# A change to a kernel

A Trainium2 kernel in Tile for eight cores. Each change is traced through the code before it is run; then its result is given, and at the end why.

## The inputs

From the reference program:

~~~python
D_MODEL = 1024
BATCH = 1
SEQ = 256
DEPTH = 1
ATT_HEADS = 8
ATT_HEAD_DIM = 64
ATT_WIDTH = ATT_HEADS * ATT_HEAD_DIM
MOBA_BLOCK = 256
MOBA_TOPK = 3
MOBA_QCHUNK = 32
HGRN_HEADS = 4
HGRN_EXPAND = 128
HGRN_VDIM = 128
HGRN_KEY_WIDTH = HGRN_HEADS * HGRN_EXPAND
HGRN_WIDTH = HGRN_HEADS * HGRN_VDIM
HGRN_CHUNK = 64
CONV_CH = 512
CONV_WIDTH = 31
N_BRANCH = 3
IN_COLS = 3 * ATT_WIDTH + 2 * HGRN_KEY_WIDTH + 2 * HGRN_WIDTH + 2 * CONV_CH + N_BRANCH * D_MODEL
N_GROUPS = 4
EXPERTS_PER_GROUP = 8
N_EXPERTS = N_GROUPS * EXPERTS_PER_GROUP
EXPERT_TOPK = 2
EXPERT_FF = 512
RMS_EPS = 1e-6
LN_EPS = 1e-5
NEG_INF = -1e30
kernel_name = 'hybrid_moba_hgrn2_conformer_hmoe'
_drawn_inputs = setup_float32
def setup_float32(seed: int = 0) -> dict:
    key = jax.random.key(0)
    ks = jax.random.split(key, 23)
    L, D = DEPTH, D_MODEL
    def nrm(k, shape, scale):
        return jax.random.normal(k, shape, jnp.float32) * scale
    return {
        'x': nrm(ks[0], (BATCH, SEQ, D), 1.0),
        'mix_norm_g': 1.0 + nrm(ks[1], (L, D), 0.02),
        'w_in': nrm(ks[2], (L, D, IN_COLS), D ** -0.5),
        'b_gate': nrm(ks[3], (L, N_BRANCH * D), 0.02),
        'q_norm_g': 1.0 + nrm(ks[4], (L, ATT_HEAD_DIM), 0.02),
        'k_norm_g': 1.0 + nrm(ks[5], (L, ATT_HEAD_DIM), 0.02),
        'lb_logits': nrm(ks[6], (L, HGRN_KEY_WIDTH), 0.1),
        'hgrn_norm_g': 1.0 + nrm(ks[7], (L, HGRN_VDIM), 0.02),
        'conv_w': nrm(ks[8], (L, CONV_WIDTH, CONV_CH), CONV_WIDTH ** -0.5),
        'conv_b': nrm(ks[9], (L, CONV_CH), 0.02),
        'conv_ln_g': 1.0 + nrm(ks[10], (L, CONV_CH), 0.02),
        'conv_ln_b': nrm(ks[11], (L, CONV_CH), 0.02),
        'w_att_o': nrm(ks[12], (L, ATT_WIDTH, D), ATT_WIDTH ** -0.5),
        'w_hgrn_o': nrm(ks[13], (L, HGRN_WIDTH, D), HGRN_WIDTH ** -0.5),
        'w_conv_o': nrm(ks[14], (L, CONV_CH, D), CONV_CH ** -0.5),
        'w_out': nrm(ks[15], (L, D, D), D ** -0.5),
        'ffn_norm_g': 1.0 + nrm(ks[16], (L, D), 0.02),
        'w_coarse': nrm(ks[17], (L, D, N_GROUPS), D ** -0.5),
        'b_coarse': nrm(ks[18], (L, N_GROUPS), 0.01),
        'w_fine': nrm(ks[19], (L, D, N_EXPERTS), D ** -0.5),
        'b_fine': nrm(ks[20], (L, N_EXPERTS), 0.01),
        'w_exp_in': nrm(ks[21], (L, N_EXPERTS, D, 2 * EXPERT_FF), D ** -0.5),
        'w_exp_out': nrm(ks[22], (L, N_EXPERTS, EXPERT_FF, D), EXPERT_FF ** -0.5),
    }
def setup_float32(seed=0):
    import zlib
    import numpy as np
    out = dict(_drawn_inputs(seed))
    spreads = {}
    factors = {'b_gate': 4.704,
     'q_norm_g': 11.907,
     'k_norm_g': 4.374,
     'hgrn_norm_g': 13.369,
     'conv_ln_b': 8.854,
     'b_coarse': 20.581,
     'b_fine': 10.177,
     'conv_b': 3.777,
     'conv_ln_g': 13.346,
     'ffn_norm_g': 4.197}
    for name, (base, spread) in spreads.items():
        noise = np.random.default_rng([zlib.crc32(name.encode()), seed]).standard_normal(out[name].shape)
        drawn = base * np.exp(spread * noise) if base else spread * noise
        out[name] = jnp.asarray(drawn.astype(out[name].dtype))
    for name, factor in factors.items():
        out[name] = (out[name] * factor).astype(out[name].dtype)
    return out
def setup_inputs():
    return {k: jnp.asarray(v).astype(jnp.bfloat16) for k, v in setup_float32(0).items()}
~~~

## The kernel

This version passes the check below. Parts that the changes do not touch are left out, as marked.

~~~python
import contextlib
import numpy as np
import ml_dtypes
from concourse import mybir
import concourse.bass as bass
X8 = ("core_a", "core_b", "hbm")
BF = mybir.dt.bfloat16
F16 = mybir.dt.float16
F32 = mybir.dt.float32
I32 = mybir.dt.int32
AF = mybir.ActivationFunctionType
OP = mybir.AluOpType
AX = mybir.AxisListType
G8 = [list(range(8))]
NQ = 4
QI = 128 // NQ
LEV = (64, 32, 16, 8, 4, 2, 1, 128)
def input_shard_spec():
    return {
        "w_exp_in": (None, X8, None, None),
        "w_exp_out": (None, X8, None, None),
        "w_att_o": (None, None, X8),
        "w_hgrn_o": (None, None, X8),
        "w_conv_o": (None, None, X8),
        "conv_w": (None, None, X8),
        "conv_b": (None, X8),
        "conv_ln_g": (None, X8),
        "conv_ln_b": (None, X8),
    }
def _tables():
    t = np.arange(128)
    cols = []
    for m in LEV[:7]:
        a = np.zeros((128, 128))
        for tt in range(128):
            b = tt // (2 * m)
            ref = b * 2 * m + m - 1
            if tt % (2 * m) >= m:
                a[ref + 1:tt + 1, tt] = 1
            else:
                a[tt + 1:ref + 1, tt] = 1
        cols.append(a)
    cols.append((t[:, None] > t[None, :]) * 1.0)
    cols.append((t[:, None] <= t[None, :]) * 1.0)
    masks = np.zeros((128, 6, 32))
    s = t % 32
    tt = np.arange(32)
    for i, m in enumerate((16, 8, 4, 2, 1)):
        masks[:, i] = ((s[:, None] // (2 * m) == tt[None] // (2 * m)) & (s[:, None] % (2 * m) < m) & (tt[None] % (2 * m) >= m))
    masks[:, 5] = s[:, None] == tt[None]
    cols.append(masks.reshape(128, 192))
    cols.append((t[:, None] < t[None, :]) * 1.0)
    cols.append(np.tile(np.arange(1, 65), (128, 1)))
    f16 = np.concatenate(cols, 1).astype(np.float16)
    eye = np.concatenate([np.eye(128), (t[:, None] % 64 == np.arange(64)[None]) * 1.0], 1).astype(np.float16)
    neg = np.where(t[None, :] > t[:, None], -1e30, 0.0).astype(ml_dtypes.bfloat16)
    return eye, f16, neg
class Ordered:
    def __init__(self, tc, eng):
        self.tc, self.eng, self.on = tc, eng, False
    def __getattr__(self, name):
        f = getattr(self.eng, name)
        def call(*a, **k):
            r = f(*a, **k)
            if self.on:
                self.tc.keep_in_program_order(r)
            return r
        return call
def kernel(tc, ins, outs):
    nc = tc.nc
    out = outs[0]
    V, S, T, P = (Ordered(tc, e) for e in (nc.vector, nc.scalar, nc.tensor, nc.gpsimd))
    def strict(on):
        V.on = S.on = T.on = P.on = on
    teye, tf16, tneg = _tables()
    ceye = nc.inline_tensor(teye, name="ceye")
    c16 = nc.inline_tensor(tf16, name="c16")
    cneg = nc.inline_tensor(tneg, name="cneg")
    sb_cm = tc.sbuf_pool(name="sb", bufs=1)
    ps_cm = tc.psum_pool(name="ps", bufs=7)
    pe_cm = tc.psum_pool(name="pe", bufs=1)
    with sb_cm as sb, ps_cm as ps, pe_cm as pe, contextlib.ExitStack() as stack:
        def bank(dt=F32, n=512, name="bank"):
            return ps.tile([128, n], dt, tag="bank", name=name)
        shared = dict(hq_z="jk0", sqk="jk1", rqk="h0", m0="jk1", m1="cb_z", m2="hg_z", hs="h0", aT="w_B",
                      SBm="cdiag", x2T="gh", x2q="ro", x2t="og", sg="w_ca", fin="w_C", part="xs", yx="E")
        def sbt(shape, dt, name):
            return sb.tile(shape, dt, tag=shared.get(name, name), name=name)
        S.preload_act_table_set("natural_log_exp_and_others")
        eyet = sbt([128, 192], F16, "eyet")
        nc.scalar.dma_start(out=eyet[:], in_=ceye[:, :])
        xs = sbt([128, 2, 1024], BF, "xs")
        for t in range(2):
            nc.sync.dma_start(out=xs[:, t], in_=ins["x"][0, 128 * t:128 * t + 128, :])
        k16 = sbt([128, tf16.shape[1]], F16, "k16")
        nc.sync.dma_start(out=k16[:], in_=c16[:, :])
        pall = nc.partition_id()
        pid = pv = ppid = pall
        ident = eyet[:, 0:128]
        eye64 = eyet[:, 128:192]
        w = ins["w_in"][0].rearrange("(k p) n -> p k n", p=128)
        wt = {}
        fifo = []
        def ld(out_, in_, depth=3.3):
            shp = list(out_.shape)
            run = shp[-1] * 2
            nb = int(np.prod(shp)) * 2
            us = nb / 330e3 * max(1.0, min(512.0 / run, 2.0))
            d = nc.sync.dma_start(out=out_, in_=in_)
            if us > 0.3:
                tot = us
                for dd, u in reversed(fifo):
                    tot += u
                    if tot > depth:
                        tc.add_manual_dep(d.ins, dd.ins.name, mybir.DependencyInfo(mybir.DependencyClass.Sync, mybir.DependencyReason.DATA), reason="queue depth")
                        break
                fifo.append((d, us))
            return d
        def wload(name, off, width):
            t_ = sbt([128, 8, width], BF, "w_" + name)
            ld(t_[:], w[:, :, bass.ds(off, width)], 5.0)
            wt[name] = t_
# ... lines 123 to 143 left out
        wh = sbt([128, 4, 128], BF, "wh")
        wout = sbt([128, 8, NQ, QI], BF, "wout")
        wr = sbt([128, 36], BF, "wr")
        brt = sbt([128, 36], BF, "brt")
        for g in range(3):
            ld(wgt[:, :, g, :], w[:, :, bass.ds(pid * 128 + 4608 + 1024 * g, 128)], 5.0)
        for src, dst, n, p in (("w_att_o", wat[:], 4, 128), ("w_conv_o", wcv[:], 8, 64), ("w_hgrn_o", wh[:], 4, 128)):
            ld(dst, ins[src][0].rearrange("(r p) n -> p r n", p=p))
        for q in range(NQ):
            ld(wout[:, :, q, :], ins["w_out"][0].rearrange("(k p) n -> p k n", p=128)[:, :, bass.ds(pid * QI + q * 8 * QI, QI)])
        we = sbt([128, 4, 8, 1024], BF, "we")
        wo = sbt([128, 4, 4, 1024], BF, "wo")
        for e in range(4):
            for q in range(NQ):
                for rr in range(2):
                    ld(we[QI * q:QI * q + QI, e, 4 * rr:4 * rr + 4], ins["w_exp_in"][0, e, q * 8 * QI:(q + 1) * 8 * QI, :].rearrange("(r i) n -> i r n", r=8)[:, 4 * rr:4 * rr + 4, :])
        QW = 8 * QI
        for q in range(NQ):
            for hlf in range(2):
                for e in (2 * hlf, 2 * hlf + 1):
                    ld(wo[:, e, :, QW * q:QW * q + QW], ins["w_exp_out"][0, e].rearrange("(f p) n -> p f n", p=128)[:, :, QW * q:QW * q + QW])
        lev = k16[:, 0:9 * 128].rearrange("p (l t) -> p l t", l=9)
        masks = k16[:, 1152:1344].rearrange("p (l t) -> p l t", l=6)
        tri = k16[:, 1344:1472]
        iota1 = k16[:, 1472:1536]
        ones16 = sbt([128, 128], F16, "ones16")
        V.memset(ones16[:], 1.0)
        wz = sbt([128, 512], BF, "wz")
        V.memset(wz[:], 0.0)
        wb = bank(name="wb")
        for i in range(8):
            T.matmul(wb[:], lhsT=wz[:, 0:128], rhs=wz[:], start=True, stop=True)
        eps6 = sbt([128, 1], F32, "eps6")
        V.memset(eps6[:], 1e-6)
        eps5 = sbt([128, 1], F32, "eps5")
        V.memset(eps5[:], 1e-5)
        blk = sbt([128, 128], F16, "blk")
        V.memset(blk[:], 0.0)
        V.memset(blk[0:64, 0:64], 1.0)
        V.memset(blk[64:128, 64:128], 1.0)
        ones32 = sbt([128, 1], F32, "ones32")
        V.memset(ones32[:], 1.0)
        P.on = True
        P.dma_start(out=rowc[:, 0:64], in_=ins["conv_w"][0, 0:31:2, :])
        P.dma_start(out=rowc[0:15, 64:128], in_=ins["conv_w"][0, 1:31:2, :])
        for g in range(3):
            n = ("conv_b", "conv_ln_g", "conv_ln_b")[g]
            P.dma_start(out=cpar[:, g, :], in_=ins[n][0:1, :].to_broadcast([128, 64]))
        imk = sbt([128, 8, 128], F16, "imk")
        V.memset(imk[:], 0.0)
        for li, m in enumerate(LEV[:7]):
            P.tensor_copy(imk[:, li].rearrange("p (n two m) -> p n two m", two=2, m=m)[:, :, 0, :], ident.rearrange("p (n two m) -> p n two m", two=2, m=m)[:, :, 0, :])
        P.tensor_copy(imk[:, 7], ident)
        P.dma_start(out=rowq[0:1, :].rearrange("o (a d) -> o a d", a=2), in_=ins["q_norm_g"][0:1, :].unsqueeze(1).to_broadcast([1, 2, 64]))
        P.dma_start(out=rowq[1:2, :].rearrange("o (a d) -> o a d", a=2), in_=ins["k_norm_g"][0:1, :].unsqueeze(1).to_broadcast([1, 2, 64]))
        ub = sbt([128, 288], F16, "ub")
        V.memset(ub[:], 0.0)
        def nosync(a, b):
            tc.add_manual_dep(a.ins, b.ins.name, mybir.DependencyInfo(mybir.DependencyClass.NoSync, mybir.DependencyReason.DATA), reason="order")
        cstg = sbt([128, 2, 8, 6], F32, "cstg")
        aga = sbt([128, 8, 256], F16, "aga")
        agc = sbt([64, 8, 256], F16, "agc")
        mT = sbt([128, 8, 256], F16, "mT")
        lga = sbt([128, 8, 74], F32, "lga")
        Hl = sbt([128, 8, 2, 128], F16, "Hl")
        rsb = sbt([128, NQ, 8, 2 * QI], BF, "rsb")
        fing = sbt([128, NQ, 2, 8, QI], BF, "fing")
        cc = stack.enter_context(tc.collective(replica_groups=G8, shared_outs=[cstg[:], aga[:], agc[:], mT[:], lga[:], Hl[:], rsb[:], fing[:]], sems=6 + 2 * NQ))
        free_sems = list(cc.sems)
        def bcast(out_, in_, **kw):
            recv = free_sems.pop(0)
            inc = cc.remote_dma_broadcast_einops(out_, in_, remote_sem=recv, **kw)
            cc.wait_inc(recv, inc, acquire=[out_])
        def warm(n):
            b = bank(name="wb")
            for i in range(n):
                T.matmul(b[:], lhsT=wz[:, 0:128], rhs=wz[:], start=True, stop=True)
        def rsqrt(dst, src, scale, eps, tmp=None):
            S.activation(tmp, src, AF.Ln, bias=eps[0:tmp.shape[0], :], scale=scale)
            S.activation(dst, tmp, AF.Exp, scale=-0.5)
        pay = sbt([128, 256], F16, "pay")
        payc = sbt([64, 256], F16, "payc")
# ... lines 226 to 231 left out
        rst = sbt([128, 2], F32, "rst")
        h0 = sbt([128, 2, 1024], F16, "h0")
        gc = sbt([128, 8], F32, "gc")
        hT = sbt([128, 8, 256], F16, "hT")
        strict(True)
        gcol = bank(name="gcol")
        T.matmul(gcol[:, 0:8], lhsT=rowg[:], rhs=ident[0:8, 0:8], start=True, stop=True)
        for i in range(5):
            T.matmul(wb[:], lhsT=wz[:, 0:128], rhs=wz[:], start=True, stop=True)
        for t in range(2):
            S.activation(jk0[:, t * 512:t * 512 + 512], xs[:, t, 0:512], AF.Square, accum_out=ss[:, t, 0:1])
            V.scalar_tensor_tensor(jk1[:, t * 512:t * 512 + 512], xs[:, t, 512:1024], 1.0, xs[:, t, 512:1024], OP.mult, OP.mult, accum_out=ss[:, t, 1:2])
            V.tensor_tensor(ss[:, t, 0:1], ss[:, t, 0:1], ss[:, t, 1:2], OP.add)
        for t in range(2):
            rsqrt(rs[:, t:t + 1], ss[:, t, 0:1], 1.0 / 1024, eps6, tmp=rst[:, t:t + 1])
        for t in range(2):
            V.tensor_scalar(h0[:, t], xs[:, t], rs[:, t:t + 1], None, OP.mult)
        V.tensor_copy(gc[:], gcol[:, 0:8])
        for k in range(8):
            b = bank(F16, 1024, "hTp")[:, 0:256]
            for t in range(2):
                T.transpose(b[:, t * 128:t * 128 + 128], h0[:, t, k * 128:k * 128 + 128], ident)
            if k in (0, 2, 3, 5, 6):
                V.tensor_scalar(hT[:, k, :], b, gc[:, k:k + 1], None, OP.mult)
            else:
                S.activation(hT[:, k, :], b, AF.Copy, scale=gc[:, k:k + 1])
        ccol = bank(name="ccol")
        T.matmul(ccol[:, 0:16], lhsT=rowc[:], rhs=ident[0:16, 0:16], start=True, stop=True)
        cw = sbt([128, 16], F32, "cw")
        V.tensor_copy(cw[:], ccol[:, 0:16])
        cdiag = sbt([128, 16, 64], F16, "cdiag")
        P.tensor_tensor(cdiag[:], eye64.unsqueeze(1).to_broadcast([128, 16, 64]), cw[:].unsqueeze(2).to_broadcast([128, 16, 64]), OP.mult)
        kneg = sbt([128, 128], BF, "kneg")
        P.dma_start(out=kneg[:], in_=cneg[:, :])
        P.dma_start(out=rows[4:5, :], in_=ins["hgrn_norm_g"][0:1, :])
        P.dma_start(out=rows[0:3, :], in_=ins["b_gate"][0].rearrange("(g n) -> g n", g=3)[:, bass.ds(ppid * 128, 128)])
        P.dma_start(out=rows[3:4, :].rearrange("o (q i) -> o q i", q=NQ), in_=ins["ffn_norm_g"][0:1].rearrange("o (q s i) -> o q s i", q=NQ, s=8)[:, :, bass.ds(ppid, 1), :].rearrange("o q s i -> o q (s i)"))
        Sm = sbt([128, 384], F16, "Sm")
        P.memset(Sm[:], 0.0)
        cols = sbt([128, 32], F32, "cols")
        qkg = sbt([128, 2], F32, "qkg")
        qg8 = sbt([128, 1], F32, "qg8")
        def params():
            pcol = bank(name="pcol")
            T.matmul(pcol[:, 0:5], lhsT=rows[:], rhs=ident[0:5, 0:5], start=True, stop=True)
            V.tensor_copy(cols[:, 0:5], pcol[:, 0:5])
        def params_qk():
            pcol = bank(name="pcol")
            T.matmul(pcol[:, 0:2], lhsT=rowq[:], rhs=ident[0:2, 0:2], start=True, stop=True)
            V.tensor_copy(qkg[:], pcol[:, 0:2])
            V.tensor_scalar(qg8[:], qkg[:, 0:1], 0.125, None, OP.mult)
        def projT(dst, wtile):
            for k in range(8):
                T.matmul(dst, lhsT=wtile(k), rhs=hT[:, k, :], start=(k == 0), stop=(k == 7), skip_group_check=True)
        def projN(dst3, wtile):
            for t in range(2):
                for k in range(8):
                    T.matmul(dst3[:, t, :], lhsT=hT[:, k, t * 128:t * 128 + 128], rhs=wtile(k), start=(k == 0), stop=(k == 7), skip_group_check=True)
        def softneg(z, name, shape):
            zc = sbt(shape, F32, name + "_z")
            V.tensor_scalar(zc[:], z, -44.0, None, OP.max)
            S.activation(zc[:], zc[:], AF.Exp, scale=-1.0)
            S.activation(zc[:], zc[:], AF.Ln, bias=1.0)
            return zc
        def sigm(z, name, shape):
            L = softneg(z, name, shape)
            S.activation(L[:], L[:], AF.Exp, scale=-1.0)
            return L
        def conv_mm():
            cab = bank(name="cab")[:, 0:256]
            projT(cab, lambda k: wcab[:, k, :])
            zb = sbt([128, 256], F32, "cb_z")
            V.tensor_scalar(zb[64:128, :], cab[64:128, :], -44.0, None, OP.max)
            S.activation(zb[64:128, :], zb[64:128, :], AF.Exp, scale=-1.0)
            S.activation(zb[64:128, :], zb[64:128, :], AF.Ln, bias=1.0)
            S.activation(zb[0:64, :], zb[64:128, :], AF.Exp, scale=-1.0)
            return cab, zb
        def conv_mul(cab, zb):
            V.tensor_tensor(ub[0:64, 30:286], cab[0:64, :], zb[0:64, :], OP.mult)
            V.tensor_copy(ub[64:128, 29:285], ub[0:64, 30:286])
        def conv_taps():
            cv = bank(name="cvb")[:, 0:128].rearrange("p (a c) -> p a c", a=2)
            for t in range(2):
                for i in range(16):
                    T.matmul(cv[:, t, :], lhsT=ub[:, t * 128 + 2 * i:t * 128 + 2 * i + 128], rhs=cdiag[:, i, :], start=(i == 0), stop=(i == 15), skip_group_check=True)
            V.tensor_tensor(yc[:], cv, cpar[:, 0:1, :].to_broadcast([128, 2, 64]), OP.add)
            for t in range(2):
                V.bn_stats(cst[:, t, :], yc[:, t, :])
# ... lines 320 to 324 left out
        def ln_a():
            for t in range(2):
                V.bn_aggr(mv[:, t, :], cstg[:, t].rearrange("p r s -> p (r s)"))
            rsqrt(rc[:], mv[:, :, 1], 1.0, eps5, tmp=rct[:])
        def ln_b():
            for t in range(2):
                V.tensor_scalar(yc[:, t, :], yc[:, t, :], mv[:, t, 0:1], rc[:, t:t + 1], OP.subtract, OP.mult)
            V.tensor_tensor(yn[:], yc[:], cpar[:, 1:2, :].to_broadcast([128, 2, 64]), OP.mult)
            V.tensor_tensor(yn[:], yn[:], cpar[:, 2:3, :].to_broadcast([128, 2, 64]), OP.add)
            yl = sbt([128, 2, 64], F32, "yn_z")
            V.tensor_scalar(yl[:], yn[:], -44.0, None, OP.max)
            return yl
        def ln_c(syn):
            V.tensor_tensor(yo[:], yn[:], syn[:], OP.mult)
            ycp = bank(F16, 1024, "ycp")
            for t in range(2):
                T.transpose(ycp[0:64, t * 128:t * 128 + 128], yo[:, t, :], ident)
            V.tensor_copy(payc[:], ycp[0:64, 0:256])
        ge = sbt([128, 3, 256], F32, "ge")
        def gate_mm(g):
            gb = bank(name="gb")[:, 0:256]
            projT(gb, lambda k: wgt[:, k, g, :])
            return gb
        def gate_mm2(g):
            gb = ebt[:, 256 * g:256 * g + 256]
            projT(gb, lambda k: wgt[:, k, g, :])
            return gb
        def gate_cl(g, gb):
            V.tensor_scalar(ge[:, g, :], gb, cols[:, g:g + 1], -44.0, OP.add, OP.max)
        def gate_act(g):
            S.activation(ge[:, g, :], ge[:, g, :], AF.Exp, scale=-1.0)
            S.activation(ge[:, g, :], ge[:, g, :], AF.Ln, bias=1.0)
            S.activation(ge[:, g, :], ge[:, g, :], AF.Exp, scale=-1.0)
# ... lines 358 to 362 left out
        E = sbt([128, 2, 9, 128], F16, "E")
        qk = sbt([128, 2, 256], F16, "qk")
        L2 = sbt([128, 2, 128], F16, "L2")
        SP = sbt([128, 2, 128], F16, "SP")
        hqz = sbt([128, 256], F32, "hq_z")
        rqk = sbt([128, 512], F32, "rqk")
        ebt = pe.tile([128, 512], F32, name="ebt")
        strict(True)
        with tc.If(pall < 4) as cmp1:
# ... lines 372 to 375 left out
            ze = sbt([128, 2, 128], F32, "ze")
            V.tensor_scalar(zc[:], ftok, -44.0, None, OP.max)
            S.activation(ze[:], zc[:], AF.Exp, scale=-1.0)
            conv_mul(*sc)
            S.activation(L2[:], ze[:], AF.Ln, bias=1.0)
            S.activation(ze[:], ze[:], AF.Ln, bias=1.0)
            projT(ebt[:, 0:256], lambda k: wt["B"][:, k, :])
            V.tensor_scalar(hqz[:], ebt[:, 0:256], -44.0, None, OP.max)
            V.tensor_tensor(SP[:], zc[:], ze[:], OP.add)
            S.activation(hqz[:], hqz[:], AF.Exp, scale=-1.0)
            S.activation(hqz[:], hqz[:], AF.Ln, bias=1.0)
# ... lines 387 to 400 left out
        P.dma_start(out=brt[:, 0:4], in_=ins["b_coarse"][0:1, :].to_broadcast([128, 4]))
        P.dma_start(out=brt[:, 4:36], in_=ins["b_fine"][0:1, :].to_broadcast([128, 32]))
        for q in range(NQ):
            P.dma_start(out=wr[QI * q:QI * q + QI, 0:4], in_=ins["w_coarse"][0, bass.ds(ppid * QI + q * 8 * QI, QI), :])
            P.dma_start(out=wr[QI * q:QI * q + QI, 4:36], in_=ins["w_fine"][0, bass.ds(ppid * QI + q * 8 * QI, QI), :])
        with tc.If(pall < 4) as cmp2:
            def half(ap, m):
                return ap.rearrange("p h (n two m) -> p h n two m", two=2, m=m)[:, :, :, 1, :]
            def emul(li):
                if li == 7:
                    V.tensor_tensor(E[:, 1, 7, :], qa[:, 1, :], E[:, 1, 7, :], OP.mult)
                else:
                    V.tensor_tensor(half(E[:, :, li, :], LEV[li]), half(qa[:], LEV[li]), half(E[:, :, li, :], LEV[li]), OP.mult)
            V.tensor_tensor(qa[:].rearrange("p a b -> p (a b)"), ebt[:, 0:256], hqz[:], OP.mult)
            for gq in range(2):
                for hf in range(2):
                    b = bank(name="dlt")
                    if gq == 0 or hf == 0:
                        T.matmul(b[:], lhsT=L2[:, hf, :], rhs=lev[:, 4 * gq:4 * gq + 4, :].rearrange("p a b -> p (a b)"), start=True, stop=False, skip_group_check=True)
                    else:
                        T.matmul(b[:, 384:512], lhsT=L2[:, hf, :], rhs=lev[:, 8, :], start=True, stop=True, skip_group_check=True)
                        T.matmul(b[:, 0:384], lhsT=L2[:, hf, :], rhs=lev[:, 4:7, :].rearrange("p a b -> p (a b)"), start=True, stop=False, skip_group_check=True)
                    n = 384 if gq and hf else 512
                    T.matmul(b[:, 0:n], lhsT=SP[:, hf, :], rhs=imk[:, 4 * gq:4 * gq + 4, :].rearrange("p a b -> p (a b)")[:, 0:n], start=False, stop=True, skip_group_check=True)
                    S.activation(E[:, hf, 4 * gq:4 * gq + 4, :].rearrange("p a b -> p (a b)"), b[:], AF.Exp, scale=-1.0)
                for li in range(4 * gq, 4 * gq + 4):
                    emul(li)
            b = bank(name="dlt")
            for hf in range(2):
                T.matmul(b[:, hf * 128:hf * 128 + 128], lhsT=SP[:, hf, :], rhs=ident, start=True, stop=True, skip_group_check=True)
            S.activation(E[:, :, 8, :], b[:, 0:256].rearrange("p (h t) -> p h t", h=2), AF.Exp, scale=-1.0)
            hgp = bank(name="hgp")[:, 0:256]
            projT(hgp, lambda k: wt["D"][:, k, :])
            SA = bank(name="SA")
            for hf in range(2):
                T.matmul(SA[0:64, hf * 128 + 64:hf * 128 + 128], lhsT=E[:, hf, 0, 0:64], rhs=E[:, hf, 0, 64:128], start=True, stop=True, skip_group_check=True)
                for b in range(2):
                    T.matmul(SA[64 * b:64 * b + 32, hf * 128 + 64 * b + 32:hf * 128 + 64 * b + 64],
                             lhsT=E[:, hf, 1, 64 * b:64 * b + 32], rhs=E[:, hf, 1, 64 * b + 32:64 * b + 64], start=True, stop=True, skip_group_check=True)
            SB = bank(name="SBk")[:, 0:384].rearrange("p (l h t) -> p l h t", l=6, h=2)
            for li in range(6):
                for hf in range(2):
                    for j in range(4):
                        sl = slice(32 * j, 32 * j + 32)
                        kk_ = E[:, hf, 2 + li, sl] if li < 5 else E[:, hf, 8, sl]
                        qq_ = E[:, hf, 2 + li, sl] if li < 5 else qa[:, hf, sl]
                        T.matmul(SB[sl, li, hf, :], lhsT=kk_, rhs=qq_, start=True, stop=True, skip_group_check=True)
            T.matmul(SA[:, 256:384], lhsT=E[:, 0, 7, :], rhs=E[:, 1, 7, :], start=True, stop=True, skip_group_check=True)
            Sm3 = Sm[:, 0:256].rearrange("p (h t) -> p h t", h=2)
            SA3 = SA[:, 0:256].rearrange("p (h t) -> p h t", h=2)
            S.copy(Sm3[0:64, :, 64:128], SA3[0:64, :, 64:128])
            for b in range(2):
                S.copy(Sm3[64 * b:64 * b + 32, :, 64 * b + 32:64 * b + 64], SA3[64 * b:64 * b + 32, :, 64 * b + 32:64 * b + 64])
            S.copy(Sm[:, 256:384], SA[:, 256:384])
            ln_a()
            sgh = sigm(hgp, "hg", [128, 256])
            SBm = sbt([128, 6, 2, 32], F32, "SBm")
            V.tensor_tensor(SBm[:], SB, masks.unsqueeze(2).to_broadcast([128, 6, 2, 32]), OP.mult)
            SBr = sbt([128, 2, 32], F32, "SBr")
            V.tensor_reduce(SBr[:], SBm[:].rearrange("p l h t -> p h t l"), AX.X, OP.add)
            ivp = bank(name="ivp")[:, 0:256].rearrange("p (t n) -> p t n", t=2)
            projN(ivp, lambda k: wt["C"][:, k, :])
            S.copy(iv[:], ivp)
            params()
            for j in range(4):
                sl = slice(32 * j, 32 * j + 32)
                V.tensor_copy(Sm3[sl, :, sl], SBr[sl, :, :])
            yl = ln_b()
            V.scalar_tensor_tensor(gh[:], hgp, cols[:, 4:5], sgh[:], OP.mult, OP.mult)
            g2b = gate_mm(2)
            oT = bank(name="oT")[:, 0:256]
            T.matmul(oT[:, 0:128], lhsT=iv[:, 0, :], rhs=Sm[:, 0:128], start=True, stop=True, skip_group_check=True)
            T.matmul(oT[:, 128:256], lhsT=iv[:, 0, :], rhs=Sm[:, 256:384], start=True, stop=False, skip_group_check=True)
            T.matmul(oT[:, 128:256], lhsT=iv[:, 1, :], rhs=Sm[:, 128:256], start=False, stop=True, skip_group_check=True)
            so = sbt([128, 256], BF, "so")
            S.activation(so[:], oT, AF.Square)
# ... lines 477 to 492 left out
        with cmp2.Else():
# ... lines 494 to 497 left out
            projN(ivp, lambda k: wt["C"][:, k, :])
            S.copy(iv[:], ivp)
            nm = sbt([128, 4], F32, "nm")
            scrs = []
# ... lines 502 to 552 left out
        T.on = True
# ... lines 554 to 579 left out
        V.tensor_tensor(m0[:], ya[:, 0:256], ge[:, 0, :], OP.mult)
        V.tensor_tensor(m0[:], m0[:], m2[:], OP.add)
        V.tensor_tensor(m1[:], yr[:, 0:256], ge[:, 1, :], OP.mult)
        V.tensor_tensor(mg[:], m0[:], m1[:], OP.add)
        warm(10)
        bcast(mT[:], mg[:], repeat="R p f -> S p R f")
# ... lines 586 to 589 left out
        x2T = sbt([128, 256], F32, "x2T")
        V.tensor_tensor(x2T[:], x2b[:, 0:256], xrT[:], OP.add)
        x2g = sbt([128, 256], F16, "x2g")
        V.tensor_scalar(x2g[:], x2T[:], cols[:, 3:4], None, OP.mult)
        x2q = sbt([128, 256], F32, "x2q")
        S.activation(x2q[:], x2T[:], AF.Square)
# ... lines 596 to 602 left out
        for t in range(2):
            T.transpose(htp[:, t * 128:t * 128 + 128], x2g[:, t * 128:t * 128 + 128], ident)
        hx = sbt([128, 256], F16, "hx")
        S.copy(hx[:], htp[:, 0:256])
        bcast(lga[:], lgx[:], repeat="R p f -> S p R f")
        bcast(Hl[:].rearrange("p r a f -> p r (a f)"), hx[:], repeat="R p f -> S p R f")
        x2n = bank(name="x2n")
        for t in range(2):
            for k in range(8):
                T.matmul(x2n[:, t * 128:t * 128 + 128], lhsT=mT[:, k, t * 128:t * 128 + 128], rhs=wo_[:, k, :], start=(k == 0), stop=(k == 7), skip_group_check=True)
        x2t = sbt([128, NQ, 2, QI], F32, "x2t")
        V.tensor_tensor(x2t[:].rearrange("p q t i -> p t q i"), x2n[:, 0:256].rearrange("p (t q i) -> p t q i", t=2, q=NQ), xsl[:], OP.add)
        warm(14)
        ls = sbt([128, 2, 37], F32, "ls")
        lgv = lga[:].rearrange("p r (t c) -> p t c r", t=2)
        V.tensor_reduce(ls[:, :, 36:37], lgv[:, :, 36:37, :], AX.X, OP.add)
        r2 = sbt([128, 2], F32, "r2")
        r2t = sbt([128, 2], F32, "r2t")
        rsqrt(r2[:], ls[:, :, 36], 1.0 / 1024, eps6, tmp=r2t[:])
        V.tensor_reduce(ls[:, :, 0:36], lgv[:, :, 0:36, :], AX.X, OP.add)
        lg = sbt([128, 2, 36], F32, "lg")
        for t in range(2):
            V.scalar_tensor_tensor(lg[:, t, :], ls[:, t, 0:36], r2[:, t:t + 1], brt[:], OP.mult, OP.add)
        cmx = sbt([128, 2], F32, "cmx")
        V.tensor_reduce(cmx[:], lg[:, :, 0:4], AX.X, OP.max)
# ... lines 628 to 631 left out
        fm = sbt([128, 2, 4, 8], F32, "fm")
        V.tensor_tensor(fm[:], lg[:, :, 4:36].rearrange("p t (g e) -> p t g e", g=4), gz[:].unsqueeze(3).to_broadcast([128, 2, 4, 8]), OP.add)
        t8 = sbt([128, 2, 8], F32, "t8")
        for t in range(2):
            V.max(t8[:, t, :], fm[:, t].rearrange("p g e -> p (g e)"))
        se = sbt([128, 2, 32], F32, "se")
        V.tensor_tensor(se[:], fm[:].rearrange("p t g e -> p t (g e)"), t8[:, :, 1:2].to_broadcast([128, 2, 32]), OP.is_ge)
        mk = sbt([128, 2, 4], F16, "mk")
        V.tensor_copy(mk[:], se[:, :, bass.ds(pv * 4, 4)])
        V.tensor_tensor(ed[:, :, 4:36], fm[:].rearrange("p t g e -> p t (g e)"), t8[:, :, 0:1].to_broadcast([128, 2, 32]), OP.subtract)
        V.tensor_scalar(ed[:], ed[:], -80.0, None, OP.max)
        ex = sbt([128, 2, 36], F32, "ex")
        S.activation(ex[:], ed[:], AF.Exp)
        rkb = bank(name="rkb")
        rk = rkb[:, 0:8].rearrange("p (a e) -> p a e", a=2)
        T.matmul(rk[:, 0, :], lhsT=tri, rhs=mk[:, 0, :], start=True, stop=True, skip_group_check=True)
        T.matmul(rk[:, 1, :], lhsT=ones16[:], rhs=mk[:, 0, :], start=True, stop=False, skip_group_check=True)
        T.matmul(rk[:, 1, :], lhsT=tri, rhs=mk[:, 1, :], start=False, stop=True, skip_group_check=True)
        T.matmul(rkb[:, 8:12], lhsT=ones16[:], rhs=mk[:, 0, :], start=True, stop=False, skip_group_check=True)
        T.matmul(rkb[:, 8:12], lhsT=ones16[:], rhs=mk[:, 1, :], start=False, stop=True, skip_group_check=True)
        warm(6)
        slt = sbt([128, 2, 4], F32, "slt")
        V.scalar_tensor_tensor(slt[:], rk, 1.0, mk[:], OP.add, OP.mult)
        selr = sbt([128, 2, 4, 64], F16, "selr")
        selw = sbt([128, 2, 4, 64], F16, "selw")
        hs = sbt([128, 8, 256], F16, "hs")
        aT = sbt([128, 4, 4, 64], BF, "aT")
        sg = sbt([128, 4, 64], F32, "sg")
        sT = sbt([128, 2, 2, 128], F16, "sT")
        yx = sbt([128, 2, 1024], BF, "yx")
        part = sbt([128, NQ, 8, 2, QI], BF, "part")
        fin = sbt([128, NQ, 2 * QI], BF, "fin")
        sel = sbt([128, 2, 4, 64], F16, "sel")
        V.tensor_tensor(sel[:].rearrange("p a e s -> p (a e) s"),
                        slt[:].rearrange("p a e -> p (a e)").unsqueeze(2).to_broadcast([128, 8, 64]),
                        iota1.unsqueeze(1).to_broadcast([128, 8, 64]), OP.is_equal)
        for a in range(2):
            V.tensor_scalar(selr[:, a].rearrange("p e s -> p (e s)"), sel[:, a].rearrange("p e s -> p (e s)"), r2[:, a:a + 1], None, OP.mult)
        V.tensor_tensor(ex[:, :, 4:36], ex[:, :, 4:36], se[:], OP.mult)
        sc = sbt([128, 2, 2], F32, "sc")
        V.tensor_reduce(sc[:, :, 0:1], ex[:, :, 0:4], AX.X, OP.add)
        V.tensor_reduce(sc[:, :, 1:2], ex[:, :, 4:36], AX.X, OP.add)
        sf = sbt([128, 2], F32, "sf")
        V.tensor_tensor(sf[:], sc[:, :, 0], sc[:, :, 1], OP.mult)
# ... lines 676 to 678 left out
        P.tensor_tensor(selw[:].rearrange("p a e s -> p (a e) s"), sel[:].rearrange("p a e s -> p (a e) s"),
                        cm[:].rearrange("p a e -> p (a e)").unsqueeze(2).to_broadcast([128, 8, 64]), OP.mult)
        last = None
        for k2 in (1, 3, 0, 2):
            b = bank(name="hsp")
            for kk in range(2):
                k = 2 * k2 + kk
                for a in range(2):
                    T.matmul(b[:, kk * 256:kk * 256 + 256], lhsT=Hl[:, k, a, :],
                             rhs=selr[:, a].rearrange("p e s -> p (e s)"), start=(a == 0), stop=(a == 1), skip_group_check=True)
            last = (V.tensor_copy if k2 % 2 else S.copy)(hs[:, 2 * k2:2 * k2 + 2, :].rearrange("p a b -> p (a b)"), b[:])
        nosync(S.preload_act_table_set("silu_and_others"), last)
        for e in range(4):
# ... lines 692 to 695 left out
            S.activation(sg[:], b[:, 0:4, :], AF.Silu)
            V.tensor_tensor(aT[:, e], b[:, 4:8, :], sg[:], OP.mult)
        stp = bank(F16, 1024, "stp")
        for p_ in range(2):
            for a in range(2):
                T.transpose(stp[:, (p_ * 2 + a) * 128:(p_ * 2 + a + 1) * 128], selw[:, a, 2 * p_:2 * p_ + 2, :].rearrange("p e s -> p (e s)"), ident)
        V.tensor_copy(sT[:].rearrange("p a b c -> p (a b c)"), stp[:, 0:512])
        def finish_q(q):
            fb = bank(name="fb")
            for r in range(8):
                T.matmul(fb[:, 0:2 * QI], lhsT=ident, rhs=rsb[:, q, r, :], start=(r == 0), stop=(r == 7))
            V.tensor_tensor(fin[:, q], fb[:, 0:2 * QI], x2t[:, q].rearrange("p a i -> p (a i)"), OP.add)
            bcast(fing[:, q], fin[:, q].rearrange("p (a i) -> p a i", a=2), repeat="R p a i -> S p a R i")
            nc.sync.dma_start(out=out[0, :, q * QW:(q + 1) * QW].rearrange("(a t) d -> t a d", a=2), in_=fing[:, q].rearrange("p a r i -> p a (r i)"))
        def g2(q, p_):
            b = bank(name="g2")
            for f in range(4):
                for ee in range(2):
                    T.matmul(b[64 * ee:64 * ee + 64, 0:QW], lhsT=aT[:, 2 * p_ + ee, f, :], rhs=wo[:, 2 * p_ + ee, f, q * QW:(q + 1) * QW], start=(f == 0), stop=(f == 3), skip_group_check=True)
            if q == NQ - 1 and p_:
                h = QW // 2
                S.copy(yx[:, p_, q * QW:q * QW + h], b[:, 0:h])
                V.tensor_copy(yx[:, p_, q * QW + h:(q + 1) * QW], b[:, h:QW])
            else:
                (V.tensor_copy if p_ else S.copy)(yx[:, p_, q * QW:(q + 1) * QW], b[:, 0:QW])
        def comb(q):
            b = bank(name="cb")
            for a in range(2):
                for p_ in range(2):
                    T.matmul(b[:, a * QW:(a + 1) * QW], lhsT=sT[:, p_, a, :], rhs=yx[:, p_, q * QW:(q + 1) * QW], start=(p_ == 0), stop=(p_ == 1), skip_group_check=True)
            for a in range(2):
                (V.tensor_copy if a else S.copy)(part[:, q, :, a, :], b[:, a * QW:(a + 1) * QW].rearrange("p (s i) -> p s i", s=8))
            bcast(rsb[:, q], part[:, q].rearrange("p s a i -> p s (a i)"), rearrange="R p S f -> S p R f")
        for q in range(NQ - 1):
            g2(q, 0)
            g2(q, 1)
            if q:
                comb(q - 1)
        q = NQ - 1
        g2(q, 0)
        comb(q - 1)
        g2(q, 1)
        finish_q(0)
        comb(q)
        for q in range(1, NQ):
            finish_q(q)
~~~

## The check

Each version is built for the chip and then run in the instruction-level simulator with its race detector on. The run must end, and the outputs must be finite and agree with the reference within bounds. A version can fail by a data race, a semaphore race, a deadlock, NaN or inf, wrong values, a read of memory that it has not written, or a refusal by the build. The simulator fills memory that was never written with NaN and refuses most reads of bytes that still belong to an earlier tile. Tile gives a tile its slot at its first write; tiles of one tag take their slots in the order in which the code first writes them, while other ready work may be reordered; a deadlock over slots is found when the kernel is built.

## Change 1, to the kernel above

~~~diff
--- before.py
+++ after.py
@@ -30,6 +30,7 @@
 def _tables():
     t = np.arange(128)
     cols = []
+    small = []
     for m in LEV[:7]:
         a = np.zeros((128, 128))
         for tt in range(128):
@@ -39,9 +40,13 @@
                 a[ref + 1:tt + 1, tt] = 1
             else:
                 a[tt + 1:ref + 1, tt] = 1
-        cols.append(a)
+        if m >= 32:
+            cols.append(a)
+        else:
+            small.append(sum(a[:, 32 * j:32 * j + 32] for j in range(4)))
     cols.append((t[:, None] > t[None, :]) * 1.0)
     cols.append((t[:, None] <= t[None, :]) * 1.0)
+    cols += small
     masks = np.zeros((128, 6, 32))
     s = t % 32
     tt = np.arange(32)
@@ -49,10 +54,8 @@
         masks[:, i] = ((s[:, None] // (2 * m) == tt[None] // (2 * m)) & (s[:, None] % (2 * m) < m) & (tt[None] % (2 * m) >= m))
     masks[:, 5] = s[:, None] == tt[None]
     cols.append(masks.reshape(128, 192))
-    cols.append((t[:, None] < t[None, :]) * 1.0)
-    cols.append(np.tile(np.arange(1, 65), (128, 1)))
     f16 = np.concatenate(cols, 1).astype(np.float16)
-    eye = np.concatenate([np.eye(128), (t[:, None] % 64 == np.arange(64)[None]) * 1.0], 1).astype(np.float16)
+    eye = np.concatenate([np.eye(128), (t[:, None] % 64 == np.arange(64)[None]) * 1.0, np.tile(np.arange(1, 65), (128, 1))], 1).astype(np.float16)
     neg = np.where(t[None, :] > t[:, None], -1e30, 0.0).astype(ml_dtypes.bfloat16)
     return eye, f16, neg
 class Ordered:
@@ -87,7 +90,7 @@
         def sbt(shape, dt, name):
             return sb.tile(shape, dt, tag=shared.get(name, name), name=name)
         S.preload_act_table_set("natural_log_exp_and_others")
-        eyet = sbt([128, 192], F16, "eyet")
+        eyet = sbt([128, 256], F16, "eyet")
         nc.scalar.dma_start(out=eyet[:], in_=ceye[:, :])
         xs = sbt([128, 2, 1024], BF, "xs")
         for t in range(2):
@@ -162,10 +165,10 @@
             for hlf in range(2):
                 for e in (2 * hlf, 2 * hlf + 1):
                     ld(wo[:, e, :, QW * q:QW * q + QW], ins["w_exp_out"][0, e].rearrange("(f p) n -> p f n", p=128)[:, :, QW * q:QW * q + QW])
-        lev = k16[:, 0:9 * 128].rearrange("p (l t) -> p l t", l=9)
-        masks = k16[:, 1152:1344].rearrange("p (l t) -> p l t", l=6)
-        tri = k16[:, 1344:1472]
-        iota1 = k16[:, 1472:1536]
+        levc = k16[:, 512:672].rearrange("p (l t) -> p l t", l=5)
+        masks = k16[:, 672:864].rearrange("p (l t) -> p l t", l=6)
+        upto = k16[:, 384:512]
+        iota1 = eyet[:, 192:256]
         ones16 = sbt([128, 128], F16, "ones16")
         V.memset(ones16[:], 1.0)
         wz = sbt([128, 512], BF, "wz")
@@ -189,11 +192,13 @@
         for g in range(3):
             n = ("conv_b", "conv_ln_g", "conv_ln_b")[g]
             P.dma_start(out=cpar[:, g, :], in_=ins[n][0:1, :].to_broadcast([128, 64]))
-        imk = sbt([128, 8, 128], F16, "imk")
+        imk = sbt([128, 2, 128], F16, "imk")
         V.memset(imk[:], 0.0)
+        imc = sbt([128, 5, 32], F16, "imc")
+        V.memset(imc[:], 0.0)
         for li, m in enumerate(LEV[:7]):
-            P.tensor_copy(imk[:, li].rearrange("p (n two m) -> p n two m", two=2, m=m)[:, :, 0, :], ident.rearrange("p (n two m) -> p n two m", two=2, m=m)[:, :, 0, :])
-        P.tensor_copy(imk[:, 7], ident)
+            dst, src = (imk[:, li], ident) if li < 2 else (imc[:, li - 2], masks[:, 5])
+            P.tensor_copy(dst.rearrange("p (n two m) -> p n two m", two=2, m=m)[:, :, 0, :], src.rearrange("p (n two m) -> p n two m", two=2, m=m)[:, :, 0, :])
         P.dma_start(out=rowq[0:1, :].rearrange("o (a d) -> o a d", a=2), in_=ins["q_norm_g"][0:1, :].unsqueeze(1).to_broadcast([1, 2, 64]))
         P.dma_start(out=rowq[1:2, :].rearrange("o (a d) -> o a d", a=2), in_=ins["k_norm_g"][0:1, :].unsqueeze(1).to_broadcast([1, 2, 64]))
         ub = sbt([128, 288], F16, "ub")
@@ -415,13 +420,18 @@
             for gq in range(2):
                 for hf in range(2):
                     b = bank(name="dlt")
+                    b4 = b.rearrange("p (l t) -> p l t", l=4)
+                    cl, ll, dl = (slice(0, 2), slice(2, 4), slice(0, 256)) if gq == 0 else (slice(2, 5), slice(0, 3), slice(384, 512))
+                    big = k16[:, 0:256] if gq == 0 else k16[:, 256 + 128 * hf:384 + 128 * hf]
+                    T.matmul(b[:, dl], lhsT=L2[:, hf, :], rhs=big, start=True, stop=False, skip_group_check=True)
+                    for j in range(4):
+                        sl = slice(32 * j, 32 * j + 32)
+                        T.matmul(b4[:, ll, sl], lhsT=L2[sl, hf, :], rhs=levc[sl, cl, :], start=False, stop=False, skip_group_check=True, tile_position=(32 * j, 0))
                     if gq == 0 or hf == 0:
-                        T.matmul(b[:], lhsT=L2[:, hf, :], rhs=lev[:, 4 * gq:4 * gq + 4, :].rearrange("p a b -> p (a b)"), start=True, stop=False, skip_group_check=True)
-                    else:
-                        T.matmul(b[:, 384:512], lhsT=L2[:, hf, :], rhs=lev[:, 8, :], start=True, stop=True, skip_group_check=True)
-                        T.matmul(b[:, 0:384], lhsT=L2[:, hf, :], rhs=lev[:, 4:7, :].rearrange("p a b -> p (a b)"), start=True, stop=False, skip_group_check=True)
-                    n = 384 if gq and hf else 512
-                    T.matmul(b[:, 0:n], lhsT=SP[:, hf, :], rhs=imk[:, 4 * gq:4 * gq + 4, :].rearrange("p a b -> p (a b)")[:, 0:n], start=False, stop=True, skip_group_check=True)
+                        T.matmul(b[:, dl], lhsT=SP[:, hf, :], rhs=imk[:].rearrange("p a b -> p (a b)") if gq == 0 else ident, start=False, stop=False, skip_group_check=True)
+                    for j in range(4):
+                        sl = slice(32 * j, 32 * j + 32)
+                        T.matmul(b4[:, ll, sl], lhsT=SP[sl, hf, :], rhs=imc[sl, cl, :], start=False, stop=(j == 3), skip_group_check=True, tile_position=(32 * j, 0))
                     S.activation(E[:, hf, 4 * gq:4 * gq + 4, :].rearrange("p a b -> p (a b)"), b[:], AF.Exp, scale=-1.0)
                 for li in range(4 * gq, 4 * gq + 4):
                     emul(li)
@@ -644,14 +654,14 @@
         S.activation(ex[:], ed[:], AF.Exp)
         rkb = bank(name="rkb")
         rk = rkb[:, 0:8].rearrange("p (a e) -> p a e", a=2)
-        T.matmul(rk[:, 0, :], lhsT=tri, rhs=mk[:, 0, :], start=True, stop=True, skip_group_check=True)
+        T.matmul(rk[:, 0, :], lhsT=upto, rhs=mk[:, 0, :], start=True, stop=True, skip_group_check=True)
         T.matmul(rk[:, 1, :], lhsT=ones16[:], rhs=mk[:, 0, :], start=True, stop=False, skip_group_check=True)
-        T.matmul(rk[:, 1, :], lhsT=tri, rhs=mk[:, 1, :], start=False, stop=True, skip_group_check=True)
+        T.matmul(rk[:, 1, :], lhsT=upto, rhs=mk[:, 1, :], start=False, stop=True, skip_group_check=True)
         T.matmul(rkb[:, 8:12], lhsT=ones16[:], rhs=mk[:, 0, :], start=True, stop=False, skip_group_check=True)
         T.matmul(rkb[:, 8:12], lhsT=ones16[:], rhs=mk[:, 1, :], start=False, stop=True, skip_group_check=True)
         warm(6)
         slt = sbt([128, 2, 4], F32, "slt")
-        V.scalar_tensor_tensor(slt[:], rk, 1.0, mk[:], OP.add, OP.mult)
+        V.tensor_tensor(slt[:], rk, mk[:], OP.mult)
         selr = sbt([128, 2, 4, 64], F16, "selr")
         selw = sbt([128, 2, 4, 64], F16, "selw")
         hs = sbt([128, 8, 256], F16, "hs")
@@ -712,19 +722,21 @@
             for f in range(4):
                 for ee in range(2):
                     T.matmul(b[64 * ee:64 * ee + 64, 0:QW], lhsT=aT[:, 2 * p_ + ee, f, :], rhs=wo[:, 2 * p_ + ee, f, q * QW:(q + 1) * QW], start=(f == 0), stop=(f == 3), skip_group_check=True)
-            if q == NQ - 1 and p_:
-                h = QW // 2
-                S.copy(yx[:, p_, q * QW:q * QW + h], b[:, 0:h])
-                V.tensor_copy(yx[:, p_, q * QW + h:(q + 1) * QW], b[:, h:QW])
-            else:
-                (V.tensor_copy if p_ else S.copy)(yx[:, p_, q * QW:(q + 1) * QW], b[:, 0:QW])
+            (V.tensor_copy if p_ else S.copy)(yx[:, p_, q * QW:(q + 1) * QW], b[:, 0:QW])
+        def g2_last(q):
+            h = QW // 2
+            for c in range(2):
+                b = bank(name="g2")
+                for f in range(4):
+                    for ee in range(2):
+                        T.matmul(b[64 * ee:64 * ee + 64, 0:h], lhsT=aT[:, 2 + ee, f, :], rhs=wo[:, 2 + ee, f, q * QW + h * c:q * QW + h * c + h], start=(f == 0), stop=(f == 3), skip_group_check=True)
+                (V.tensor_copy if c else S.copy)(yx[:, 1, q * QW + h * c:q * QW + h * c + h], b[:, 0:h])
         def comb(q):
-            b = bank(name="cb")
             for a in range(2):
+                b = bank(name="cb")
                 for p_ in range(2):
-                    T.matmul(b[:, a * QW:(a + 1) * QW], lhsT=sT[:, p_, a, :], rhs=yx[:, p_, q * QW:(q + 1) * QW], start=(p_ == 0), stop=(p_ == 1), skip_group_check=True)
-            for a in range(2):
-                (V.tensor_copy if a else S.copy)(part[:, q, :, a, :], b[:, a * QW:(a + 1) * QW].rearrange("p (s i) -> p s i", s=8))
+                    T.matmul(b[:, 0:QW], lhsT=sT[:, p_, a, :], rhs=yx[:, p_, q * QW:(q + 1) * QW], start=(p_ == 0), stop=(p_ == 1), skip_group_check=True)
+                (V.tensor_copy if a else S.copy)(part[:, q, :, a, :], b[:, 0:QW].rearrange("p (s i) -> p s i", s=8))
             bcast(rsb[:, q], part[:, q].rearrange("p s a i -> p s (a i)"), rearrange="R p S f -> S p R f")
         for q in range(NQ - 1):
             g2(q, 0)
@@ -734,7 +746,7 @@
         q = NQ - 1
         g2(q, 0)
         comb(q - 1)
-        g2(q, 1)
+        g2_last(q)
         finish_q(0)
         comb(q)
         for q in range(1, NQ):
~~~

### Trace

1. Hunks, in order.
   - `_tables`: levels with m below 32 fold to 32 columns in `small`. The strictly-lower table `tri` and the counting table leave `f16`, and the counting table joins `eye`.
   - `eyet` grows from 192 to 256 columns.
   - `levc`, `masks`, `upto` and `iota1` become new views.
   - `imk` shrinks to two levels, and `imc` [128, 5, 32] is new.
   - The `dlt` loop: four banks of tag `bank`, now with K=32 matmuls carrying `tile_position=(32 * j, 0)`.
   - `rkb`: `upto` replaces `tri`, and the `+1` leaves `slt`.
   - The tail: `g2_last` takes two banks, and `comb` takes one bank per `a`.

2. Column offsets of `f16`. Levels 64 and 32 give 0:256, the `>` table 256:384, the `<=` table 384:512, five folded tables 512:672, and masks of 192 columns 672:864. The views `k16[:, 512:672]`, `k16[:, 672:864]` and `k16[:, 384:512]` match. The tile is sized by `tf16.shape[1]`, now 864, so no view leaves it.

3. Does folding lose anything? For m=16 a column tt has ones only inside its own block of 2m=32 rows, and smaller m gives smaller blocks. `sum(a[:, 32 * j:32 * j + 32] ...)` therefore puts row block j's own 32x32 diagonal block in rows 32j to 32j+31. Reading `levc[sl, cl, :]` with K limited to `sl` recovers columns 32j to 32j+31 of the old product. The arithmetic is equivalent.

4. `imc`. For li=2, m=16, `src` is `masks[:, 5]`, the folded identity, split n=1, two=2, m=16. For li=6, m=1, n is 16. Each copies the first half of each pair, as the old code did on `ident`. `V.memset(imc[:], 0.0)` writes the remainder first, and `masks` comes from the `k16` DMA already issued. GpSimd reads and writes SBUF only. These bytes all have a writer.

5. Levels in the `dlt` loop.
   - gq=0: `cl` 0:2 (m=16, 8) goes to `ll` 2:4, and `dl` 0:256 takes levels 64 and 32. The bank's 512 columns are covered.
   - gq=1: `cl` 2:5 (m=4, 2, 1) goes to `ll` 0:3. `dl` 384:512 takes the `>` table for hf=0 and `<=` for hf=1, as `lev[:, 7]` and `lev[:, 8]` did.
   - The SP term on `dl` is `imk`, then `ident`, then nothing for gq=1, hf=1, equal to the old `n = 384`.

6. Do the accumulate flags survive? Only `b[:, dl]` has `start=True`. It writes 128 partitions, so it clears the written-bits over the whole 2 KiB bank in all four quadrants. The first L2 tile at columns `ll`, `sl` finds clear bits and overwrites; the SP tile then adds. No later `start=True` reaches the bank before the Exp read. Missing `stop=True` on some columns changes no value, since the Trainium skill's PSUM page gives `last_mm` no effect on the data. The values are right if the writes land.

7. Are the row tiles ordered against each other? Take gq=0, hf=0. The j loop issues four matmuls back to back:
   `T.matmul(b4[:, ll, sl], lhsT=L2[sl, hf, :], rhs=levc[sl, cl, :], ... tile_position=(32 * j, 0))`.
   Operands sit on partitions 0-31, 32-63, 64-95 and 96-127: row tiles 0, 32, 64 and 96. Each `lhsT` is [32, 128], so every output spans partitions 0-127 and hence all four quadrants. Each writes 2 x 32 = 64 fp32 columns of one bank. j=0 writes 256:288 and 384:416; j=1 writes 288:320 and 416:448. The columns are disjoint, but the bank and quadrants are the same.

8. Does issue order close that? The Trainium skill's TensorE page describes such row tiles running concurrently, starting about 4 ns apart. In-order start and end does not stop their streams overlapping. Its PSUM page says different row tiles cannot access one bank at the same time and that software must synchronize them; two such TensorE writes into one bank and quadrant raise a collision at four or more fp32 columns per matmul. Here there are 64, and 96 for gq=1.

9. Could something printed separate them? `Ordered` only calls `keep_in_program_order`, which gives queue order. Two TensorE instructions get queue order only, and no manual dependency or semaphore stands between j and j+1. The SP loop over `imc[sl, cl, :]` repeats the pattern, so there are eight exposed runs of four over the four banks. The old code used K=128 throughout here, so it had no row tiles. Its narrow outputs in `SA` and `SB` are column tiles of full-K matmuls, a different case.

10. Operand legality. Starts 0, 32, 64 and 96 are allowed row positions; both operands start at the same partition, and 64 or 96 moving columns fit. `b4 = b.rearrange(...)` is called on the tile itself where other printed uses slice first; no printed line settles whether a tile offers that method, so only a small build risk is noted.

11. The rank path. `upto` at [t, t'] is 1 for t <= t', so rk already includes the token itself; the old strict count plus 1 equals it. `V.tensor_tensor(slt[:], rk, mk[:], OP.mult)` has one PSUM input and one SBUF input. `iota1` reads `eyet[:, 192:256]`, filled by the first DMA from the widened 256-column `ceye`. These agree.

12. The tail. `g2_last` with c=0 and c=1 writes `yx` columns 768:896 and 896:1024 of slot 1, matching the old halves. Its 64-partition outputs use K=128, hence column tiles. `comb` takes two banks one after the other, each read by its own copy before `bcast`, and the tag has 7 slots, so no bank is held while another is awaited.

13. Weighing. Tables, ranks and tail keep their values. The fault is in steps 7 to 9: concurrent row tiles write one PSUM bank and quadrant with nothing between them. It is met in the first `dlt` bank on the cores of `cmp1`'s and `cmp2`'s `pall < 4` branch. The forecast is a PSUM bank conflict, with the residual doubt that the checker may treat one engine's queue as ordered.

Verdict before the run: it fails with a data race (chance of passing: 27 in 100).

### Result

The version failed with a data race.

~~~text
concourse.bass_interp.WorkerRaceCondition: Worker process crashed during simulation: 1 (exit code 1), 2 (exit code 1), 3 (exit code 1), 4 (exit code 1)
Worker 1 raised bass_rust.PsumBankConflict: PSUM bank conflict (core 0): PE WRITE(dlt_533) and the earlier PE WRITE(dlt_533) both use PSUM bank 5, partitions 0-31, and nothing orders them: the earlier instruction is PE instruction #194 and engine PE is only synchronized with PE instructions through #110. PSUM collision: two Tensor Engine matmuls from different row tiles (stationary operands at SBUF partitions 0 and 32, tiling mode 32x128) write the same PSUM bank quadrant (partitions 0-127 and 0-127) without ordering. The PE array runs different row tiles of one tiling mode concurrently; on tr [cut]
Prior Instruction I-535 :  PE Matmult out=[dt.float32@dlt_533_set+256:[[512, 128], [128, 2], [1, 32]]] in=[dt.float16@k16_109_set+512:[[864, 32], [1, 64]], dt.float16@L2_351_set:[[256, 32], [1, 128]]] start_tensor_calc=False stop_tensor_calc=False tile_size=(32, 128) tile_position=(0, 0) ldweights=False  layer=timed_kernel
Current Instruction I-536 :  PE Matmult out=[dt.float32@dlt_533_set+288:[[512, 128], [128, 2], [1, 32]]] in=[dt.float16@k16_109_set+28160:[[864, 32], [1, 64]], dt.float16@L2_351_set+8192:[[256, 32], [1, 128]]] start_tensor_calc=False stop_tensor_calc=False tile_size=(32, 128) tile_position=(32, 0) ldweights=False  layer=timed_kernel
Prior Instruction Traceback:
File "kernel.py", line 429, in kernel
T.matmul(b4[:, ll, sl], lhsT=L2[sl, hf, :], rhs=levc[sl, cl, :], start=False, stop=False, skip_group_check=True, tile_position=(32 * j, 0))
File "kernel.py", line 67, in call
r = f(*a, **k)
~~~

## Trying a fix

Steps 7 to 9 found it: I-535 is j=0 (`dlt_533` column 256, `k16` partitions 0-31), I-536 is j=1 (column 288, byte 28160 in `k16`, partitions 32-63), both in bank 5. Each row tile needs its own bank, for the L2 and SP loops alike.

~~~diff
--- before.py
+++ after.py
@@ -421,19 +421,24 @@
                 for hf in range(2):
                     b = bank(name="dlt")
-                    b4 = b.rearrange("p (l t) -> p l t", l=4)
-                    cl, ll, dl = (slice(0, 2), slice(2, 4), slice(0, 256)) if gq == 0 else (slice(2, 5), slice(0, 3), slice(384, 512))
+                    n = 128 if gq else 256
                     big = k16[:, 0:256] if gq == 0 else k16[:, 256 + 128 * hf:384 + 128 * hf]
-                    T.matmul(b[:, dl], lhsT=L2[:, hf, :], rhs=big, start=True, stop=False, skip_group_check=True)
-                    for j in range(4):
-                        sl = slice(32 * j, 32 * j + 32)
-                        T.matmul(b4[:, ll, sl], lhsT=L2[sl, hf, :], rhs=levc[sl, cl, :], start=False, stop=False, skip_group_check=True, tile_position=(32 * j, 0))
-                    if gq == 0 or hf == 0:
-                        T.matmul(b[:, dl], lhsT=SP[:, hf, :], rhs=imk[:].rearrange("p a b -> p (a b)") if gq == 0 else ident, start=False, stop=False, skip_group_check=True)
-                    for j in range(4):
-                        sl = slice(32 * j, 32 * j + 32)
-                        T.matmul(b4[:, ll, sl], lhsT=SP[sl, hf, :], rhs=imc[sl, cl, :], start=False, stop=(j == 3), skip_group_check=True, tile_position=(32 * j, 0))
-                    S.activation(E[:, hf, 4 * gq:4 * gq + 4, :].rearrange("p a b -> p (a b)"), b[:], AF.Exp, scale=-1.0)
-                for li in range(4 * gq, 4 * gq + 4):
+                    sp = gq == 0 or hf == 0
+                    T.matmul(b[:, 0:n], lhsT=L2[:, hf, :], rhs=big, start=True, stop=not sp, skip_group_check=True)
+                    if sp:
+                        T.matmul(b[:, 0:n], lhsT=SP[:, hf, :], rhs=imk[:].rearrange("p a b -> p (a b)") if gq == 0 else ident, start=False, stop=True, skip_group_check=True)
+                    lo, hi = (7, 8) if gq else (0, 2)
+                    S.activation(E[:, hf, lo:hi, :].rearrange("p a b -> p (a b)"), b[:, 0:n], AF.Exp, scale=-1.0)
+                for li in ((7,) if gq else (0, 1)):
                     emul(li)
+            for j in range(4):
+                sl = slice(32 * j, 32 * j + 32)
+                b = bank(name="dlt")
+                for hf in range(2):
+                    T.matmul(b[:, 160 * hf:160 * hf + 160], lhsT=L2[sl, hf, :], rhs=levc[sl, :, :].rearrange("p l t -> p (l t)"), start=True, stop=False, skip_group_check=True, tile_position=(32 * j, 0))
+                    T.matmul(b[:, 160 * hf:160 * hf + 160], lhsT=SP[sl, hf, :], rhs=imc[sl, :, :].rearrange("p l t -> p (l t)"), start=False, stop=True, skip_group_check=True, tile_position=(32 * j, 0))
+                for hf in range(2):
+                    S.activation(E[:, hf, 2:7, sl], b[:, 160 * hf:160 * hf + 160].rearrange("p (l t) -> p l t", l=5), AF.Exp, scale=-1.0)
+            for li in range(2, 7):
+                emul(li)
             b = bank(name="dlt")
             for hf in range(2):
~~~

Each `dlt` bank now sees one row position, and a reused slot waits for the Exp reads. A row tile fills 2 x 160 = 320 of 512 columns; each L2/SP pair ends before the next `start=True`. Levels 0-1, 2-6 and 7 cover E's first eight levels. Every bank is read before the next is needed, so no slot deadlock. SBUF is unchanged. Remaining risks: a race with left-out users of the slots, and a fault hidden in the tail. Chance of passing: 84 in 100.

The patched version passed the check.

The run confirms separate `dlt` banks for the four row tiles; the patched version was not run on a chip. It cures the fault: a reused slot waits for its Exp reads. The folded tables and K=32 matmuls stay. It gives up the shared bank: eight banks in place of four, and twelve Exp calls in place of four. The L2 and SP changes were not tested apart. "byte 28160" is false: it is an element offset, 32 x 864 + 512.

## Why change 1 failed

The deciding rule is in the Trainium skill's PSUM page and in the message: different row tiles of one tiling mode may not write one bank quadrant at once, and software must order them. The full 128-row contractions protected these lines before the change, since they made no row tiles.

A chip would meet the fault too: such writes were measured on trn2 to raise error 1004 at four or more fp32 columns per matmul.

The trace in hindsight. The forecast of a failure was right. Steps 7 to 9 decided it, and they hold.

One slip is in step 1: "The strictly-lower table `tri`"; the code builds it from `t[:, None] < t[None, :]`, rows below columns, so it is strictly upper. Step 11 used it correctly as a strict count, so nothing followed from the slip.

The failing run settles two doubts: `b.rearrange` on the tile builds (step 10), and the detector does not take the PE queue as order between row tiles (step 13). The folded tables, the rank path and the tail stay in the patched version, which passed.

To carry over. When a full matmul is split along K into row tiles at different start partitions, check whether two of them write one quadrant of one PSUM bank with no semaphore wait between them: disjoint columns and queue order do not separate row tiles of one tiling mode.
